# Start-up rebalancing of the weight splitting across the scalar, Pool and Vector engines, with warm-up matmuls ahead of the input transposes

A Trainium2 kernel in raw Bass, reviewed for correctness before it was run.

## The reference

~~~python
import jax, jax.numpy as jnp
from jax import lax
import numpy as np
D_MODEL = 1024
BATCH = 1
SEQ = 512
DEPTH = 1
CHUNK = 64
Q_BLOCK = 64
ROPE_THETA = 500000.0
EPS = 1e-6
A_HEADS = 8
A_HEAD_DIM = 64
A_WIDTH = A_HEADS * A_HEAD_DIM
IDX_HEADS = 16
IDX_DIM = 64
TOPK_MAX = 256
B_HEADS = 4
B_HEAD_DIM = 128
B_WIDTH = B_HEADS * B_HEAD_DIM
CONV_WIDTH = 4
IN_SIZES = (
    A_WIDTH, A_WIDTH, A_WIDTH, A_WIDTH,
    IDX_HEADS * IDX_DIM, IDX_DIM, IDX_HEADS,
    B_WIDTH, B_WIDTH, B_WIDTH, B_WIDTH, B_WIDTH,
    B_HEADS, B_HEADS,
    D_MODEL, D_MODEL,
)
N_IN = sum(IN_SIZES)
kernel_name = 'hybrid_dsa_mlstm_gated_merge'
def rmsnorm(x, g):
    x32 = x.astype(jnp.float32)
    y = x32 * lax.rsqrt(jnp.mean(x32 * x32, axis=-1, keepdims=True) + EPS)
    return (y * g.astype(jnp.float32)).astype(x.dtype)
def head_norm(x, g):
    shp = x.shape
    x32 = x.astype(jnp.float32).reshape(shp[:-1] + (B_HEADS, B_HEAD_DIM))
    mu = jnp.mean(x32, axis=-1, keepdims=True)
    var = jnp.mean(jnp.square(x32 - mu), axis=-1, keepdims=True)
    y = ((x32 - mu) * lax.rsqrt(var + EPS)).reshape(shp)
    return (y * g.astype(jnp.float32)).astype(x.dtype)
def partial_rope(x, pos):
    d = x.shape[-1]
    rd = d // 4
    half = rd // 2
    inv = ROPE_THETA ** (-(jnp.arange(half, dtype=jnp.float32) * 2.0 / rd))
    ang = pos.astype(jnp.float32)[:, None] * inv[None, :]
    cos = jnp.cos(ang)[:, None, :]
    sin = jnp.sin(ang)[:, None, :]
    x32 = x.astype(jnp.float32)
    x1, x2, rest = x32[..., :half], x32[..., half:rd], x32[..., rd:]
    out = jnp.concatenate([x1 * cos - x2 * sin, x1 * sin + x2 * cos, rest], axis=-1)
    return out.astype(x.dtype)
def causal_conv(u, w, b):
    K = w.shape[0]
    S = u.shape[1]
    up = jnp.pad(u, ((0, 0), (K - 1, 0), (0, 0)))
    return sum(up[:, j:j + S] * w[j] for j in range(K)) + b
def dsa_attention(q, k, v, qi, ki, wi, k_sel):
    Bsz, S, H, Dh = q.shape
    nblk = S // Q_BLOCK
    kchunk = jnp.arange(S) // CHUNK
    ki32 = ki.astype(jnp.float32)
    def blocks(a):
        return jnp.moveaxis(a.reshape((Bsz, nblk, Q_BLOCK) + a.shape[2:]), 1, 0)
    qpos = jnp.arange(S).reshape(nblk, Q_BLOCK)
    def one_block(args):
        q_b, qi_b, wi_b, pos_b = args
        s_idx = jnp.einsum('bthd,bsd->bths', qi_b.astype(jnp.float32), ki32) * (IDX_DIM ** -0.5)
        score = jnp.einsum('bth,bths->bts', wi_b.astype(jnp.float32), jax.nn.relu(s_idx))
        qchunk = pos_b // CHUNK
        admissible = kchunk[None, :] <= qchunk[:, None]
        score = jnp.where(admissible[None], score, -jnp.inf)
        _, idx = lax.top_k(score, k_sel)
        valid = (idx // CHUNK) <= qchunk[None, :, None]
        k_g = jax.vmap(lambda kb, ib: kb[ib])(k, idx)
        v_g = jax.vmap(lambda vb, ib: vb[ib])(v, idx)
        logits = jnp.einsum('bthd,btjhd->bthj', q_b.astype(jnp.float32),
                            k_g.astype(jnp.float32)) * (Dh ** -0.5)
        logits = jnp.where(valid[:, :, None, :], logits, -jnp.inf)
        p = jax.nn.softmax(logits, axis=-1)
        out = jnp.einsum('bthj,btjhd->bthd', p, v_g.astype(jnp.float32))
        return out.astype(q.dtype)
    out = lax.map(one_block, (blocks(q), blocks(qi), blocks(wi), qpos))
    return jnp.moveaxis(out, 0, 1).reshape(Bsz, S, H * Dh)
def mlstm_chunkwise(q, k, v, log_i, log_f):
    Bsz, H, S, dk = q.shape
    dv = v.shape[-1]
    nc = S // CHUNK
    def to_chunks(a):
        a = a.astype(jnp.float32)
        return jnp.moveaxis(a.reshape((Bsz, H, nc, CHUNK) + a.shape[3:]), 2, 0)
    xs = (to_chunks(q), to_chunks(k), to_chunks(v), to_chunks(log_i), to_chunks(log_f))
    causal = jnp.tril(jnp.ones((CHUNK, CHUNK), dtype=bool))
    def step(carry, xc):
        C, n, m = carry
        qc, kc, vc, li, lf = xc
        b = jnp.cumsum(lf, axis=-1)
        D = jnp.where(causal, b[..., :, None] - b[..., None, :] + li[..., None, :], -jnp.inf)
        m_inter = b + m[..., None]
        m_t = jnp.maximum(m_inter, jnp.max(D, axis=-1))
        w_inter = jnp.exp(m_inter - m_t)
        P = jnp.exp(D - m_t[..., None])
        s_qk = jnp.einsum('bhtd,bhsd->bhts', qc, kc) * P
        num = (w_inter[..., None] * jnp.einsum('bhtd,bhde->bhte', qc, C)
               + jnp.einsum('bhts,bhse->bhte', s_qk, vc))
        den = w_inter * jnp.einsum('bhtd,bhd->bht', qc, n) + jnp.sum(s_qk, axis=-1)
        h = num / jnp.maximum(jnp.abs(den), jnp.exp(-m_t))[..., None]
        b_L = b[..., -1]
        g = b_L[..., None] - b + li
        m_new = jnp.maximum(b_L + m, jnp.max(g, axis=-1))
        decay = jnp.exp(b_L + m - m_new)
        wk = jnp.exp(g - m_new[..., None])
        C_new = decay[..., None, None] * C + jnp.einsum('bhs,bhsd,bhse->bhde', wk, kc, vc)
        n_new = decay[..., None] * n + jnp.einsum('bhs,bhsd->bhd', wk, kc)
        return (C_new, n_new, m_new), h
    init = (jnp.zeros((Bsz, H, dk, dv), jnp.float32),
            jnp.zeros((Bsz, H, dk), jnp.float32),
            jnp.zeros((Bsz, H), jnp.float32))
    _, hs = lax.scan(step, init, xs)
    return jnp.moveaxis(hs, 0, 2).reshape(Bsz, H, S, dv)
def setup_inputs(seed: int = 0) -> dict:
    key = jax.random.key(seed)
    ks = jax.random.split(key, 12)
    f32 = jnp.float32
    x = jax.random.normal(ks[0], (BATCH, SEQ, D_MODEL), f32)
    norm_g = 1.0 + 0.05 * jax.random.normal(ks[1], (DEPTH, D_MODEL), f32)
    w_in = jax.random.normal(ks[2], (DEPTH, D_MODEL, N_IN), f32) * D_MODEL ** -0.5
    conv_w = jax.random.normal(ks[3], (DEPTH, CONV_WIDTH, 2 * B_WIDTH), f32) * CONV_WIDTH ** -0.5
    conv_b = 0.02 * jax.random.normal(ks[4], (DEPTH, 2 * B_WIDTH), f32)
    b_igate = 0.1 * jax.random.normal(ks[5], (DEPTH, B_HEADS), f32)
    b_fgate = 3.0 + 3.0 * jax.random.uniform(ks[6], (DEPTH, B_HEADS), f32)
    head_norm_g = 1.0 + 0.05 * jax.random.normal(ks[7], (DEPTH, B_WIDTH), f32)
    w_branch_a = jax.random.normal(ks[8], (DEPTH, A_WIDTH, D_MODEL), f32) * A_WIDTH ** -0.5
    w_branch_b = jax.random.normal(ks[9], (DEPTH, B_WIDTH, D_MODEL), f32) * B_WIDTH ** -0.5
    w_out = jax.random.normal(ks[10], (DEPTH, D_MODEL, D_MODEL), f32) * D_MODEL ** -0.5
    final_norm_g = 1.0 + 0.05 * jax.random.normal(ks[11], (D_MODEL,), f32)
    return {'x': x, 'norm_g': norm_g, 'w_in': w_in, 'conv_w': conv_w, 'conv_b': conv_b,
            'b_igate': b_igate, 'b_fgate': b_fgate, 'head_norm_g': head_norm_g,
            'w_branch_a': w_branch_a, 'w_branch_b': w_branch_b, 'w_out': w_out,
            'final_norm_g': final_norm_g}
def reference(x, norm_g, w_in, conv_w, conv_b, b_igate, b_fgate, head_norm_g,
              w_branch_a, w_branch_b, w_out, final_norm_g):
    Bsz, S, _ = x.shape
    pos = jnp.arange(S)
    k_sel = min(TOPK_MAX, S // 4)
    offsets = np.cumsum(IN_SIZES)[:-1]
    for l in range(DEPTH):
        h = rmsnorm(x, norm_g[l])
        (a_q, a_k, a_v, a_z, i_q, i_k, i_w,
         b_q, b_k, b_v, b_z, b_o, b_i, b_f, g_a, g_b) = jnp.split(h @ w_in[l], offsets, axis=-1)
        q_a = partial_rope(a_q.reshape(Bsz, S, A_HEADS, A_HEAD_DIM), pos)
        k_a = partial_rope(a_k.reshape(Bsz, S, A_HEADS, A_HEAD_DIM), pos)
        v_a = a_v.reshape(Bsz, S, A_HEADS, A_HEAD_DIM)
        q_i = partial_rope(i_q.reshape(Bsz, S, IDX_HEADS, IDX_DIM), pos)
        k_i = partial_rope(i_k[:, :, None, :], pos)[:, :, 0]
        w_i = i_w * IDX_HEADS ** -0.5
        o_a = dsa_attention(q_a, k_a, v_a, q_i, k_i, w_i, k_sel)
        y_a = (o_a * jax.nn.silu(a_z)) @ w_branch_a[l]
        qk_b = jax.nn.silu(causal_conv(jnp.concatenate([b_q, b_k], axis=-1), conv_w[l], conv_b[l]))
        q_b, k_b = jnp.split(qk_b, 2, axis=-1)
        def heads(t):
            return t.reshape(Bsz, S, B_HEADS, B_HEAD_DIM).transpose(0, 2, 1, 3)
        log_i = (b_i + b_igate[l]).astype(jnp.float32).transpose(0, 2, 1)
        log_f = jax.nn.log_sigmoid((b_f + b_fgate[l]).astype(jnp.float32)).transpose(0, 2, 1)
        cell = mlstm_chunkwise(heads(q_b), heads(k_b) * B_HEAD_DIM ** -0.5, heads(b_v), log_i, log_f)
        cell = cell.transpose(0, 2, 1, 3).reshape(Bsz, S, B_WIDTH).astype(x.dtype)
        h_b = head_norm(jax.nn.sigmoid(b_o) * cell, head_norm_g[l])
        y_b = (h_b * jax.nn.silu(b_z)) @ w_branch_b[l]
        merged = jax.nn.sigmoid(g_a) * y_a + jax.nn.sigmoid(g_b) * y_b
        x = x + merged @ w_out[l]
    return rmsnorm(x, final_norm_g)
_drawn_inputs = setup_inputs
def setup_inputs(seed=0):
    import zlib
    import numpy as np
    out = dict(_drawn_inputs(seed))
    spreads = {}
    factors = {'conv_b': 8.0, 'b_igate': 8.0, 'head_norm_g': 3.752}
    for name, (base, spread) in spreads.items():
        noise = np.random.default_rng([zlib.crc32(name.encode()), seed]).standard_normal(out[name].shape)
        drawn = base * np.exp(spread * noise) if base else spread * noise
        out[name] = __import__('jax').numpy.asarray(drawn.astype(out[name].dtype))
    for name, factor in factors.items():
        out[name] = (out[name] * factor).astype(out[name].dtype)
    return out
~~~

## The kernel before

This version passed the check below.

Parts that the change does not touch are left out, as marked.

~~~python
from contextlib import ExitStack
import concourse.bass as bass
from concourse import mybir
ALU = mybir.AluOpType
ACT = mybir.ActivationFunctionType
F32 = mybir.dt.float32
F32R = mybir.dt.float32r
P = 128
D_MODEL = 1024
SEQ = 512
CHUNK = 64
EPS = 1e-6
A_HEADS, A_DIM = 8, 64
IDX_HEADS, IDX_DIM = 16, 64
B_HEADS, B_DIM = 4, 128
CONV_WIDTH = 4
TOPK = min(256, SEQ // 4)
ROPE_THETA = 500000.0
ROT = A_DIM // 4
HALF = ROT // 2
WIDTH = 512
TILES = SEQ // P
KT = D_MODEL // P
KW = WIDTH // P
SIZES = (("aq", 512), ("ak", 512), ("av", 512), ("az", 512), ("iq", 1024), ("ik", 64), ("iw", 16),
         ("bq", 512), ("bk", 512), ("bv", 512), ("bz", 512), ("bo", 512), ("bi", 4), ("bf", 4),
         ("ga", 1024), ("gb", 1024))
COL = {}
N_IN = 0
for _name, _size in SIZES:
    COL[_name] = N_IN
    N_IN += _size
SMALL_A = IDX_DIM + IDX_HEADS
SMALL = SMALL_A + 2 * B_HEADS
GROUPS = ("iq0", "iq1", "aq", "ak", "bq", "bk", "bv", "av", "bo", "bz", "az")
GROUP_COL = {"iq0": COL["iq"], "iq1": COL["iq"] + WIDTH, **{n: COL[n] for n in GROUPS[2:]}}
CHAN_GROUPS = ("bq", "bk")
UNITS = [("small", 0)] + [(g, j) for g in GROUPS for j in ((3, 2, 1) if g in ("iq0", "iq1") else range(TILES))]
UNIT = {u: n for n, u in enumerate(UNITS)}
N_IQ = 6
STAGED = [u for u in UNITS if u[0] in ("iq0", "iq1", "aq", "ak")]
SLOT = 1024
N_SMALL_SLOTS = 1
GATE0 = N_SMALL_SLOTS + 4 * len(GROUPS)
OUT0 = GATE0 + 3 * KT
N_SLOTS = OUT0 + KT
DVE_SLOTS = (0, OUT0 + 2, OUT0 + 4, OUT0 + 6, OUT0 + 7)
RAW = 3
LAST_PLACE = OUT0 + KT - 2
LATE0 = OUT0 + KT - 3
SPLIT = 7
RELUS = 2
def group_slot(g):
    return N_SMALL_SLOTS + 4 * GROUPS.index(g)
SCORES = [(i, h) for i in (3, 2, 1) for h in range(IDX_HEADS)]
ATTN = [(i, h) for i in range(TILES) for h in range(A_HEADS)]
def first_quarter(g):
    return 4 * [u[0] for u in UNITS].index(g)
def score_place(s):
    return first_quarter("iq1") + 4 + (4 * s) // 5
def attn_place(s):
    return first_quarter("bo") + 7 + s
SPLIT_AT = {attn_place(A_HEADS * i - 6) if i else attn_place(-3): i for i in range(TILES)}
def plan():
    at = {}
# ... lines 66 to 99 left out
SIDE, FIRST = plan()
OUT_UNITS = [(i, s, slice(s * WIDTH, (s + 1) * WIDTH)) for i in range(TILES) for s in range(2)][:-1] + \
    [(TILES - 1, 1, slice(WIDTH, WIDTH + WIDTH // 2)), (TILES - 1, 2, slice(WIDTH + WIDTH // 2, 2 * WIDTH))]
LAST_SIDE = ("out_a_chan", TILES - 1)
RING_OF = {"small_tok": "tr", "ik_chan": "tr", "gate_rows": "tr", "gate_cols": "tr", "stage_chan": "tr",
# ... lines 105 to 122 left out
BANK, BEFORE, ORDER = fills()
OUT_ORDER = sorted([("out_a_chan", j) for j in range(TILES)] + [("out_b_chan", j) for j in range(TILES)],
                   key=ORDER.get)
ROUNDS = TOPK // 8
# ... lines 127 to 139 left out
TOPK_AT = round_plan()
NO_KEY = -3.0e38
TAKEN = -3.3e38
BETWEEN = -3.15e38
MASKED = -1.0e30
def hybrid_kernel(nc, x, norm_g, w_in, conv_w, conv_b, b_igate, b_fgate, head_norm_g,
                  w_branch_a, w_branch_b, w_out, final_norm_g, ident_d, rope_d, out):
    ctx = ExitStack()
    with ctx:
        def sem(name):
            return ctx.enter_context(nc.semaphore(name))
# ... lines 151 to 219 left out
        PACKED = P * TILES * (TILES + 1) // 2
# ... lines 221 to 226 left out
        score = at("score", [P, 3, WIDTH], F32, z_b)
        mask0 = score[:, 0, 2 * P:3 * P]
        x_tok = at("x_tok", [P, TILES, D_MODEL], F32, z_c)
        small_chan = at("small_chan", [SMALL, SEQ], F32, z_c)
# ... lines 231 to 264 left out
        w_last = [at("w_last_hi", [P, SLOT], F32R, z_a), at("w_last_lo", [P, SLOT], F32R, z_a + 4096)]
        y_tok = at("y_tok", [P, 2, D_MODEL], F32, z_hlo)
        y_norm = at("y_norm", [P, 2, D_MODEL], F32, z_hlo + 8192)
        square = at("square", [P, 2, WIDTH], F32, z_g1)
        pj = [ctx.enter_context(nc.psum_tensor(f"pj{b}", [P, WIDTH], F32)) for b in range(2)]
        tr = [ctx.enter_context(nc.psum_tensor(f"tr{b}", [P, WIDTH], F32)) for b in range(2)]
        qb = [ctx.enter_context(nc.psum_tensor(f"qb{b}", [P, WIDTH], F32)) for b in range(2)]
        ob = [ctx.enter_context(nc.psum_tensor(f"ob{b}", [P, WIDTH], F32)) for b in range(2)]
        start_banks = [pj[0], pj[1], tr[0], tr[1], qb[0], qb[1], ob[0], ob[1]]
        BANKS = {"tr": tr, "q": qb, "o": ob}
        x_in = [sem(f"x_in{j}") for j in range(TILES)]
        const_in = sem("const_in")
        late_in = sem("late_in")
        norm_row_in = sem("norm_row_in")
        final_row_in = sem("final_row_in")
        x_again_in = sem("x_again_in")
        raw_in = [sem(f"raw_in{r}") for r in range(RAW + N_SLOTS - LATE0)]
        hi_made = sem("hi_made")
        lo_by_pool = sem("lo_by_pool")
        lo_by_dve = sem("lo_by_dve")
        slot_used = sem("slot_used")
        x_squared = sem("x_squared")
        x_root = sem("x_root")
        x_scaled = sem("x_scaled")
        x_turned = sem("x_turned")
        h_hi_made = sem("h_hi_made")
        h_lo_made = sem("h_lo_made")
        unit_full = sem("unit_full")
        unit_out = sem("unit_out")
        side_done = sem("side_done")
        small_copied = sem("small_copied")
        ik_ready = sem("ik_ready")
        ik_hi_made = sem("ik_hi_made")
        ik_lo_made = sem("ik_lo_made")
        v_ones_made = sem("v_ones_made")
        rows_read = sem("rows_read")
        gate_in = sem("gate_in")
# ... lines 302 to 354 left out
        act_step = sem("act_step")
        pool_step = sem("pool_step")
        block = ctx.enter_context(nc.Block())
        def slot_pos(n):
            if n < GATE0:
                return n % SPLIT
            if n < OUT0:
                return (GATE0 + 3 * ((n - GATE0) // 3 % 2) + (n - GATE0) % 3) % SPLIT
            if n == LAST_PLACE:
                return SPLIT
            return (n - OUT0 + GATE0 + 6 - (n > LAST_PLACE)) % SPLIT
        def split_slot(n):
            p = slot_pos(n)
            return (w_last[0][:, :], w_last[1][:, :]) if p == SPLIT else (w_hi[:, p, :], w_lo[:, p, :])
        def raw_place(n):
            return n % RAW if n < LATE0 else RAW + n - LATE0
        def raw_slot(n):
            return w_raw[:, n % RAW, :] if n < LATE0 else w_late[n - LATE0][:, :]
        def slot_before(n):
            for m in range(n - 1, -1, -1):
                if slot_pos(m) == slot_pos(n):
                    return m
            return None
        def out_bank(m):
            return (len(UNITS) + 2 * KT + m) % 2
        def wait_lo(eng, n):
            if n in DVE_SLOTS:
                eng.wait_ge(lo_by_dve, DVE_SLOTS.index(n) + 1)
            else:
                eng.wait_ge(lo_by_pool, sum(1 for m in range(n + 1) if m not in DVE_SLOTS))
        def remainder(eng, n):
            eng.wait_ge(hi_made, n + 1)
            m = slot_size(n)
            hi, lo = split_slot(n)
            eng.tensor_tensor(lo[:, 0:m], raw_slot(n)[:, 0:m], hi[:, 0:m].bitcast(F32), ALU.subtract).then_inc(lo_by_dve if n in DVE_SLOTS else lo_by_pool, 1)
        def slot_size(n):
            return KT * SMALL if n == 0 else SLOT
        def bank_of(job):
            return BANKS[RING_OF[job[0]]][BANK[job]]
        def wait_full(eng, job):
            eng.wait_ge(side_done, ORDER[job] + 1)
        def wait_read(eng, job):
            kind = job[0]
            if kind == "small_tok":
                eng.wait_ge(small_copied, 1)
            elif kind == "ik_chan":
                eng.wait_ge(ik_lo_made, 1)
            elif kind == "gate_rows":
                eng.wait_ge(rows_read, 2 - job[1])
            elif kind == "gate_cols":
# ... lines 405 to 424 left out
            else:
                eng.wait_ge(o_lo, OUT_ORDER.index(job) + 1)
        def wait_unit_read(eng, u):
            if u >= len(UNITS) + 2 * KT:
# ... lines 429 to 431 left out
            elif UNITS[u] in STAGED:
                eng.wait_ge(rotated, STAGED.index(UNITS[u]) + 1)
            elif UNITS[u][0] in CHAN_GROUPS:
                eng.wait_ge(conv_done, u - UNIT[("bq", 0)] + 1)
# ... lines 436 to 441 left out
        def wait_slot_used(eng, n):
            if n < N_SMALL_SLOTS:
                eng.wait_ge(unit_full, 1)
            elif n < GATE0:
# ... lines 446 to 448 left out
                else:
                    eng.wait_ge(unit_full, max(u for u, v in enumerate(UNITS) if v[0] == GROUPS[g]) + 1)
            elif n < OUT0:
                c, q = divmod(n - GATE0, 3)
                if q < 2:
# ... lines 454 to 483 left out
        def _(sp):
# ... lines 485 to 490 left out
            def load(n):
                r = raw_place(n)
                if RAW <= n < LATE0:
                    wait_lo(sp, n - RAW)
                raw = raw_slot(n)
                if n == 0:
                    small = raw[:, 0:KT * SMALL].rearrange("p (k n) -> p k n", n=SMALL)
                    sp.dma_start(small[:, :, 0:SMALL_A], w_in_k[:, :, COL["ik"]:COL["ik"] + SMALL_A])\
                        .then_inc(raw_in[r], 16)
                    sp.dma_start(small[:, :, SMALL_A:SMALL], w_in_k[:, :, COL["bi"]:COL["bi"] + 2 * B_HEADS])\
                        .then_inc(raw_in[r], 16)
                elif n < GATE0:
                    g, q = divmod(n - N_SMALL_SLOTS, 4)
                    c = GROUP_COL[GROUPS[g]]
                    sp.dma_start(raw.rearrange("p (k n) -> p k n", n=WIDTH),
                                 w_in_k[:, 2 * q:2 * q + 2, c:c + WIDTH]).then_inc(raw_in[r], 16)
                elif n < OUT0:
                    c, q = divmod(n - GATE0, 3)
                    dst = raw.rearrange("p (k n) -> p k n", n=P)
                    if q < 2:
                        col = COL["ga" if q == 0 else "gb"] + c * P
                        sp.dma_start(dst, w_in_k[:, :, col:col + P]).then_inc(raw_in[r], 16)
                    else:
                        sp.dma_start(dst[:, 0:KW, :], wa_k[:, :, c * P:(c + 1) * P]).then_inc(raw_in[r], 16)
                        sp.dma_start(dst[:, KW:2 * KW, :], wb_k[:, :, c * P:(c + 1) * P]).then_inc(raw_in[r], 16)
                else:
                    k = n - OUT0
                    sp.dma_start(raw, w_out[k * P:(k + 1) * P, :]).then_inc(raw_in[r], 16)
            for n in range(LATE0):
                if n == OUT0:
                    wait_full(sp, LAST_SIDE)
                    for late in range(LATE0, N_SLOTS):
# ... lines 523 to 530 left out
                if n == group_slot("bo"):
                    sp.wait_ge(relu_used, len(SCORES))
                    sp.dma_start(norm_b_row[:, :], head_norm_g.partition_broadcast(P)).then_inc(norm_row_in, 16)
            wait_slot_used(sp, OUT0 - 2)
            sp.dma_start(x_again[:, :, :], x_t).then_inc(x_again_in, 16)
            sp.wait_ge(branch_full, 2 * KT)
            sp.dma_start(final_row[:, :], final_norm_g.partition_broadcast(P)).then_inc(final_row_in, 16)
            out_t = out.rearrange("(t p) d -> p t d", p=P)
            for i in range(TILES):
                sp.wait_ge(y_scaled, i + 1)
                sp.dma_start(out_t[:, i, 0:WIDTH], y_norm[:, i % 2, 0:WIDTH]).then_inc(stored[i % 2], 16)
            for b in range(2):
                sp.wait_ge(stored[b], 32 * TILES // 2)
        def raw_count(n):
            def dmas(m):
                return 2 if m == 0 or (GATE0 <= m < OUT0 and (m - GATE0) % 3 == 2) else 1
            return 16 * sum(dmas(m) for m in range(n + 1) if raw_place(m) == raw_place(n))
        @block.gpsimd
        def _(pool):
            pool.memset(one_col[:, :], 1.0)
            pool.memset(eps_col[:, 0:1], EPS)
            pool.memset(eps_col[:, 1:2], 4 * EPS).then_inc(eps_made, 1)
            pool.memset(mask0, 0.0).then_inc(pool_step, 1)
            pool.wait_ge(pool_step, 1)
            pool.memset(mask0[0:CHUNK, CHUNK:P], MASKED)
            def side(p):
                if p == first_quarter("bo") + 4:
                    wait_full(pool, ("pv_b", B_HEADS - 1, TILES - 1))
                    pool.wait_ge(lo_by_pool, sum(1 for m in range(group_slot("bz") + 2) if m not in DVE_SLOTS))
                    for e in range(2):
                        other = slice((1 - e) * A_DIM, (2 - e) * A_DIM)
                        pool.memset(q_lo[other, :, e, :, :].bitcast(F32), 0.0).then_inc(q_lo_zeroed, 1)
                        pool.wait_ge(q_lo_zeroed, e + 1)
                for job in SIDE.get(p, []):
                    if job[0] == "qk_b":
                        h, j = job[1:]
                        e = h * TILES + j
                        pool.wait_ge(decay_made, e + 1)
                        d = decay[:, e % 2, 0:P]
                        pool.affine_select(out=d, in_=d, compare_op=ALU.is_ge, fill=0.0, base=0,
                                           pattern=[[1, P]], channel_multiplier=-1).then_inc(decay_cut, 1)
            for n in range(N_SMALL_SLOTS, N_SMALL_SLOTS + 4):
                remainder(pool, n)
            for u, (g, j) in enumerate(UNITS):
                if slots_quarter(u) < 0:
                    for n in unit_slots(u):
                        remainder(pool, n)
                for q in range(4):
                    side(4 * u + q)
                    if q == slots_quarter(u):
                        for n in unit_slots(u):
                            remainder(pool, n)
                if (g, j) == ("bq", 0):
                    wait_full(pool, ("score", len(SCORES) - 1))
                    pool.memset(v_b[:, :, :, B_DIM:B_DIM + 1], 1.0).then_inc(v_ones_made, 1)
                if g == "bz":
                    if j == 0:
                        pool.wait_ge(norm_row_in, 16)
                    pool.wait_ge(zt_made, j + 1)
                    pool.tensor_tensor(gated[:, j % 2, :], gated[:, j % 2, :], norm_b_row[:, :], ALU.mult)\
                        .then_inc(zg_scaled, 1)
            for c in range(KT):
                for n in range(GATE0 + 3 * (c + 1), GATE0 + 3 * (c + 2)):
                    if n not in DVE_SLOTS:
                        remainder(pool, n)
                if c == KT - 1:
                    for n in range(OUT0 + 3, N_SLOTS):
                        if n not in DVE_SLOTS:
                            remainder(pool, n)
                pool.wait_ge(m_hi_made, c + 1)
                pool.tensor_tensor(m_lo[:, c, :], prod[:, c % 2, 0, :], m_hi[:, c, :].bitcast(F32), ALU.subtract)\
                    .then_inc(m_lo_made, 1)
        @block.scalar
        def _(act):
# ... lines 605 to 613 left out
            for j in range(TILES):
                act.wait_ge(x_in[j], 16)
                act.activation(x_norm[:, j, :], x_tok[:, j, :], ACT.Square, accum_out=sumsq[:, j:j + 1])\
                    .then_inc(x_squared, 1)
                act.wait_ge(x_squared, j + 1)
                act.activation(rstd[:, j:j + 1], sumsq[:, j:j + 1], ACT.Sqrt, bias=eps_col[:, 0:1],
                               scale=1.0 / D_MODEL).then_inc(x_root, 1)
            def round_slot(n):
                act.wait_ge(raw_in[raw_place(n)], raw_count(n))
                if n == LAST_PLACE:
                    act.wait_ge(branch_full, 2 * KT - 1)
                elif slot_before(n) is not None:
                    wait_slot_used(act, slot_before(n))
                m = slot_size(n)
                act.activation(split_slot(n)[0][:, 0:m], raw_slot(n)[:, 0:m], ACT.Copy).then_inc(hi_made, 1)
            round_slot(0)
            act.wait_ge(const_in, 32)
            for k in range(KT):
                act.wait_ge(x_turned, k + 1)
                act.activation(h_hi[:, k, :], start_banks[k][:, :], ACT.Copy, scale=norm_col[:, k:k + 1])\
                    .then_inc(h_hi_made, 1)
                if k in (1, 4, 7):
                    round_slot(1 + k // 3)
            round_slot(4)
            def job_side(job):
                kind = job[0]
                if kind == "ik_chan":
                    wait_full(act, job)
                    act.activation(ik_hi[:, :], bank_of(job)[:, :], ACT.Copy).then_inc(ik_hi_made, 1)
                elif kind == "small_tok":
                    act.wait_ge(gate_in, 1)
                    link(act.activation(gate_t[:, :, :], gate_t[:, :, :], ACT.Exp, scale=-1.0))
                    act.activation(gate_t[:, :, :], gate_t[:, :, :], ACT.Ln, bias=one_col[:, 0:1])\
                        .then_inc(gate_ln, 1)
                elif kind == "gate_cols":
                    act.wait_ge(gate_tok_made, 1)
                    act.activation(en_m[:, :, :], gate_tok[:, 1, :, :], ACT.Exp).then_inc(en_made, 1)
                elif kind == "stage_chan" and STAGED[job[1]][0] == "aq":
                    j = STAGED[job[1]][1]
                    wait_full(act, job)
                    act.activation(q_a[:, :, j * P:(j + 1) * P],
# ... lines 655 to 701 left out
            def evacuate(u):
                g, j = UNITS[u]
                src = pj[u % 2]
                done = unit_out
                act.wait_ge(unit_full, u + 1)
                if g == "small":
                    act.activation(small_chan[:, :], src[0:SMALL, :], ACT.Copy).then_inc(done, 1)
                elif g in ("iq0", "iq1", "aq", "ak"):
                    n = STAGED.index((g, j))
                    if n >= 2:
                        old = ("stage_chan", n - 2)
# ... lines 713 to 729 left out
                else:
                    n = 4 * ("bo", "bz", "az").index(g) + j
                    if 2 <= n < 2 + TILES:
                        act.wait_ge(bo_scaled, n - 1)
# ... lines 734 to 760 left out
            for u, (g, j) in enumerate(UNITS):
                if slots_quarter(u) < 0:
                    for n in unit_slots(u):
                        round_slot(n)
                for q in range(4):
                    if q == 3:
# ... lines 767 to 771 left out
                    if q == slots_quarter(u):
                        for n in unit_slots(u):
                            round_slot(n)
                    if q == 3 and UNITS[u - 1][0] in CHAN_GROUPS:
                        b = UNITS[u - 1][1] + (0 if UNITS[u - 1][0] == "bq" else B_HEADS)
# ... lines 777 to 783 left out
            for c in range(KT):
                for n in range(GATE0 + 3 * (c + 1), GATE0 + 3 * (c + 2)):
                    round_slot(n)
                for s in range(2):
                    if c == KT - 1:
                        round_slot(OUT0 + 3 + s)
                    u = len(UNITS) + 2 * c + s
                    act.wait_ge(unit_full, u + 1)
                    if c >= 2:
                        act.wait_ge(sig_used, 2 * (c - 2) + s + 1)
                    if c == 0 and s == 0:
                        act.wait_ge(gated_made, 2 * TILES)
                    act.activation(sig[:, c % 2, s, :], pj[u % 2][:, :], ACT.Sigmoid).then_inc(sig_made, 1)
                    if c == 0 and s == 0:
                        job_side(LAST_SIDE)
                if c == KT - 1:
                    for n in range(OUT0 + 5, N_SLOTS):
                        round_slot(n)
                act.wait_ge(merged, c + 1)
                act.activation(m_hi[:, c, :], prod[:, c % 2, 0, :], ACT.Copy).then_inc(m_hi_made, 1)
# ... lines 804 to 823 left out
        def _(dve):
            steps = [0]
            def link(ins):
                steps[0] += 1
                ins.then_inc(dve_step, 1)
                dve.wait_ge(dve_step, steps[0])
            for j in range(TILES):
                dve.wait_ge(x_root, j + 1)
                link(dve.reciprocal(rstd[:, j:j + 1], rstd[:, j:j + 1]))
                dve.tensor_scalar(x_norm[:, j, :], x_tok[:, j, :], rstd[:, j:j + 1], None, ALU.mult)\
                    .then_inc(x_scaled, 1)
            remainder(dve, 0)
            dve.wait_ge(const_in, 32)
            for k in range(KT):
                dve.wait_ge(h_hi_made, k + 1)
                dve.scalar_tensor_tensor(out=h_lo[:, k, :], in0=start_banks[k][:, :], scalar=norm_col[:, k:k + 1],
                                         in1=h_hi[:, k, :].bitcast(F32), op0=ALU.mult, op1=ALU.subtract)\
                    .then_inc(h_lo_made, 1)
            dve.wait_ge(late_in, 16 * 5)
            def rotate_from_bank(dst, src, cos, sin):
                heads = src.rearrange("p h (a d) -> p h a d", d=HALF)
                dve.tensor_tensor(heads[:, :, 2:4, :], heads[:, :, 1::-1, :],
                                  sin.rearrange("p h (a d) -> p h a d", d=HALF), ALU.mult)
                link(dve.tensor_tensor(dst[..., 0:ROT], src[..., 0:ROT], cos, ALU.mult))
                return dve.tensor_tensor(dst[..., 0:ROT], src[..., ROT:2 * ROT], dst[..., 0:ROT], ALU.add)
            def rotate(dst, src, tmp, cos, sin):
                link(dve.tensor_tensor(tmp[..., 0:HALF], src[..., HALF:ROT], sin[..., 0:HALF], ALU.mult))
                link(dve.tensor_tensor(tmp[..., HALF:ROT], src[..., 0:HALF], sin[..., HALF:ROT], ALU.mult))
                link(dve.tensor_tensor(dst[..., 0:ROT], src[..., 0:ROT], cos, ALU.mult))
                return dve.tensor_tensor(dst[..., 0:ROT], dst[..., 0:ROT], tmp, ALU.add)
            def absolute(dst, src):
                return dve.scalar_tensor_tensor(out=dst, in0=src, scalar=-1.0, in1=src, op0=ALU.mult, op1=ALU.max)
            def small(job):
                wait_full(dve, job)
                dve.tensor_copy(small_tok[:, :, :],
                                bank_of(job)[:, 0:TILES * SMALL].rearrange("p (t n) -> p t n", n=SMALL))\
                    .then_inc(small_copied, 1)
# ... lines 861 to 895 left out
            def score_step(job):
# ... lines 897 to 909 left out
                if h == IDX_HEADS - 1:
                    dve.wait_ge(relu_used, s + 1)
                    link(dve.memset(score[0:CHUNK, i - 1, w - CHUNK:w], NO_KEY))
            def top_round(i, r):
                w = (i + 1) * P
# ... lines 915 to 917 left out
                if r == ROUNDS - 1:
                    link(dve.tensor_scalar(acc, acc, BETWEEN, MASKED, ALU.is_gt, ALU.mult))
            def conv(b):
                u = UNIT[("bq", 0)] + b
                dve.wait_ge(unit_out, u + 1)
                for t in range(CONV_WIDTH - 1):
                    late = CONV_WIDTH - 1 - t
                    acc = conv_acc[:, b % 2, late:SEQ]
                    ins = dve.scalar_tensor_tensor(
                        out=acc, in0=pj[u % 2][:, 0:SEQ - late],
                        scalar=conv_w_col[:, b, t:t + 1], in1=acc, op0=ALU.mult, op1=ALU.add)
                    if t < CONV_WIDTH - 2:
# ... lines 930 to 933 left out
            def job_side(job):
# ... lines 935 to 965 left out
                elif kind == "qk_a":
                    s = job[1]
                    i, h = ATTN[s]
                    w = (i + 1) * P
                    mask = mask0 if i == 0 else score[:, i - 1, 0:w]
                    wait_full(dve, job)
                    if s >= 2:
# ... lines 973 to 995 left out
                elif kind in ("out_a_chan", "out_b_chan"):
                    j = job[1]
                    n = OUT_ORDER.index(job)
                    hi, lo = (oa_hi, oa_lo) if kind == "out_a_chan" else (ob_hi, ob_lo)
                    dve.wait_ge(o_hi, n + 1)
# ... lines 1001 to 1017 left out
            def unit(u):
                g, j = UNITS[u]
                if g in ("iq0", "iq1", "aq", "ak"):
                    n = STAGED.index((g, j))
                    dve.wait_ge(unit_out, u + 1)
                    st = stage[:, n % 2, :].rearrange("p (h d) -> p h d", d=A_DIM)
                    src = pj[u % 2][:, :].rearrange("p (h d) -> p h d", d=A_DIM)
                    cos = rope[:, j, 0, :].unsqueeze(1).to_broadcast([P, A_HEADS, ROT])
                    sin = rope[:, j, 1, :].unsqueeze(1).to_broadcast([P, A_HEADS, ROT])
# ... lines 1027 to 1040 left out
                elif g in ("bz", "az"):
                    n = 4 * ("bo", "bz", "az").index(g) + j
                    m = n - 4
                    dve.wait_ge(gate_t_made, n + 1)
# ... lines 1045 to 1047 left out
                    ins = dve.scalar_tensor_tensor(out=ring, in0=gate_ring[n % 2][:, :], scalar=1.0,
                                                   in1=pj[u % 2][:, :], op0=ALU.add, op1=ALU.mult)
                    ins.then_inc(zt_made, 1)
                    if g == "bz":
# ... lines 1052 to 1076 left out
                    dve.tensor_tensor(ring, ring, o_a[:, j, :], ALU.mult).then_inc(gated_made, 1)
            for u in range(len(UNITS)):
                for q in range(4):
                    p = 4 * u + q
                    if p in SPLIT_AT:
                        split_queries(SPLIT_AT[p])
                    for job in SIDE.get(p, []):
                        job_side(job)
                    for i, r in TOPK_AT.get(p, []):
                        top_round(i, r)
                    if q == 0 and u > 0:
                        unit_rest(u - 1)
                unit(u)
            unit_rest(len(UNITS) - 1)
            for c in range(KT):
                if c == 0:
                    job_side(LAST_SIDE)
                if c == KT - 1:
                    for n in DVE_SLOTS[1:3]:
                        remainder(dve, n)
                for s in range(2):
                    n = 2 * c + s
                    u = len(UNITS) + n
                    if c == KT - 1 and s == 1:
                        remainder(dve, OUT0 + 6)
                    wait_unit_read(dve, u)
                    dve.wait_ge(branch_full, n + 1)
                    if c >= 2:
                        dve.wait_ge(m_lo_made, c - 1)
                    bank = (qb if s == 0 else ob)[c % 2]
                    dve.tensor_tensor(prod[:, c % 2, s, :], bank[:, :], sig[:, c % 2, s, :], ALU.mult)\
                        .then_inc(sig_used, 1)
                dve.wait_ge(sig_used, 2 * c + 2)
                dve.tensor_tensor(prod[:, c % 2, 0, :], prod[:, c % 2, 0, :], prod[:, c % 2, 1, :], ALU.add)\
                    .then_inc(merged, 1)
            remainder(dve, OUT0 + 7)
            dve.wait_ge(x_again_in, 16)
            dve.wait_ge(final_row_in, 16)
            for m, (i, piece, cols) in enumerate(OUT_UNITS):
# ... lines 1116 to 1123 left out
                if piece == 0 and i >= 2:
                    dve.wait_ge(y_scaled, i - 1)
                    dve.wait_ge(y_scaled_act, i - 1)
                    dve.wait_ge(stored[i % 2], 32)
                dve.tensor_tensor(y_tok[:, i % 2, cols], pj[out_bank(m)][:, 0:width], x_again[:, i, cols], ALU.add)\
                    .then_inc(y_added, 1)
                dve.wait_ge(y_added, m + 1)
# ... lines 1131 to 1133 left out
                    dve.wait_ge(y_root, i + 1)
                    dve.reciprocal(out_rstd[:, i:i + 1], out_rstd[:, i:i + 1]).then_inc(y_rstd, 1)
                    dve.wait_ge(y_rstd, i + 1)
                    dve.wait_ge(y_gained, m + 1)
                    dve.tensor_scalar(y_norm[:, i % 2, 0:WIDTH], y_norm[:, i % 2, 0:WIDTH], out_rstd[:, i:i + 1], None,
                                      ALU.mult).then_inc(y_scaled, 1)
        @block.tensor
        def _(pe):
            def three(bank, a, b, first, last):
                (a_hi, a_lo), (b_hi, b_lo) = a, b
                pe.matmul(bank, a_hi, b_hi, start=first, stop=False)
                pe.matmul(bank, a_hi, b_lo, start=False, stop=False)
                return pe.matmul(bank, a_lo, b_hi, start=False, stop=last)
            def w_part(n, a, b):
                hi, lo = split_slot(n)
                return hi[:, a:b], lo[:, a:b]
            def h_part(k, a, b):
                return h_hi[:, k, a:b], h_lo[:, k, a:b]
            pe.wait_ge(const_in, 32)
            for j in range(TILES):
                pe.wait_ge(x_scaled, j + 1)
                for k in range(KT):
                    ins = pe.transpose(start_banks[k][:, j * P:(j + 1) * P], x_norm[:, j, k * P:(k + 1) * P], ident[:, :])
                    if j == TILES - 1:
                        ins.then_inc(x_turned, 1)
            def side(job):
                kind = job[0]
                bank = bank_of(job)
                if BEFORE[job] is not None:
                    wait_read(pe, BEFORE[job])
                if kind == "small_tok":
                    wait_unit_read(pe, 0)
                    for j in range(TILES):
                        ins = pe.transpose(bank[:, j * SMALL:(j + 1) * SMALL], small_chan[:, j * P:(j + 1) * P],
                                           ident[0:SMALL, 0:SMALL])
                elif kind == "ik_chan":
                    pe.wait_ge(ik_ready, 1)
# ... lines 1171 to 1189 left out
                elif kind == "score":
# ... lines 1191 to 1195 left out
                    if s in (0, 8, 24, 40):
                        wait_read(pe, ("stage_chan", STAGED.index(("iq0" if h < 8 else "iq1", i))))
                    queries = iq_parts[:, h % 2, h // 2, (i - 1) * P:i * P]
                    pe.matmul(bank[:, 0:w], queries, ik_hi[:, 0:w], start=True, stop=False)
                    ins = pe.matmul(bank[:, 0:w], queries, ik_lo[:, 0:w], start=False, stop=True)
                elif kind == "decay_rows":
                    h = job[1]
                    one_head = head_row[:, h:h + 1].to_broadcast([B_HEADS, P])
                    pe.matmul(bank[:, :], one_head, neg_m_hi[:, :], start=True, stop=False)
                    ins = pe.matmul(bank[:, :], one_head, neg_m_lo[:, :], start=False, stop=True)
                elif kind == "qk_b":
                    h, j = job[1:]
                    if j == 0:
                        pe.wait_ge(qk_b_ready, 2 * B_HEADS if h == 0 else 1)
                    ins = pe.matmul(bank[:, 0:SEQ - j * P], qk_b[:, B_HEADS + h, j * P:(j + 1) * P],
                                    qk_b[:, h, j * P:SEQ], start=True, stop=True)
                elif kind == "pv_b":
                    h, i = job[1:]
# ... lines 1214 to 1221 left out
                elif kind == "qk_a":
# ... lines 1223 to 1231 left out
                    e, b = h % 2, h // 2
                    pe.matmul(bank[:, 0:w], q_twice[:, i % 2, e, b, :], k_parts[:, e, b, 0:w], start=True, stop=False)
                    ins = pe.matmul(bank[:, 0:w], q_lo[:, i % 2, e, b, :], k_parts[:, e, b, 0:w], start=False, stop=True)
                elif kind == "probs_chan":
                    s = job[1]
# ... lines 1237 to 1246 left out
                elif kind in ("out_a_chan", "out_b_chan"):
                    pe.wait_ge(gated_made, OUT_ORDER.index(job) + 1)
                    ring = gated[:, OUT_ORDER.index(job) % 2, :]
                    for b in range(KW):
                        ins = pe.transpose(bank[:, b * P:(b + 1) * P], ring[:, b * P:(b + 1) * P], ident[:, :])
                ins.then_inc(side_done, 1)
            for u, (g, j) in enumerate(UNITS):
                bank = pj[u % 2]
                if u >= 2:
                    wait_unit_read(pe, u - 2)
# ... lines 1257 to 1282 left out
            for c in range(KT):
                for s in range(2):
# ... lines 1285 to 1288 left out
                    for k in range(KT):
                        ins = three(pj[u % 2][:, :], w_part(n, k * P, (k + 1) * P), h_part(k, 0, SEQ), k == 0, k == KT - 1)
                    ins.then_inc(unit_full, 1)
                    if c == 0 and s == 0:
# ... lines 1293 to 1305 left out
            for m, (i, piece, cols) in enumerate(OUT_UNITS):
                wait_unit_read(pe, len(UNITS) + 2 * KT + m - 2)
                t = slice(i * P, (i + 1) * P)
                bank = pj[out_bank(m)][:, 0:cols.stop - cols.start]
                for k in range(KT):
                    if m == 0:
                        pe.wait_ge(m_lo_made, k + 1)
                        wait_lo(pe, OUT0 + k)
                    ins = three(bank, (m_hi[:, k, t], m_lo[:, k, t]), w_part(OUT0 + k, cols.start, cols.stop),
                                k == 0, k == KT - 1)
                ins.then_inc(unit_full, 1)
_INS = ["x", "norm_g", "w_in", "conv_w", "conv_b", "b_igate", "b_fgate", "head_norm_g",
# ... lines 1318 to 1324 left out
def kernel(**inputs):
# ... lines 1326 to 1330 left out
    def give(name, a):
        arrays[name] = a
        args.append(nc.dram_tensor(name, a.shape, mybir.dt.from_np(a.dtype), kind="ExternalInput").ap())
# ... lines 1334 to 1344 left out
    args.append(nc.dram_tensor("out_0", (SEQ, D_MODEL), F32, kind="ExternalOutput").ap())
# ... lines 1346 to 1349 left out
~~~

## The change

The change shortens the start of the kernel. Pool now rounds weight slots 1 and 2 itself, and the Vector engine takes the remainder of slot 4, so the scalar engine can run through the `h_hi` evacuations without interleaved rounding. A short run of throwaway matmuls on `mask0` keeps the PE busy before `x_norm` is ready, so that its clock is already raised when the transposes and projections begin. The semaphore counts for rounded and remainder slots are re-derived from `POOL_ROUNDS` and `DVE_SLOTS`.

~~~diff
--- before.py
+++ after.py
@@ -43,9 +43,11 @@
 N_SMALL_SLOTS = 1
 GATE0 = N_SMALL_SLOTS + 4 * len(GROUPS)
 OUT0 = GATE0 + 3 * KT
 N_SLOTS = OUT0 + KT
-DVE_SLOTS = (0, OUT0 + 2, OUT0 + 4, OUT0 + 6, OUT0 + 7)
+POOL_ROUNDS = (1, 2)
+WARM = 13
+DVE_SLOTS = (0, 4, OUT0 + 2, OUT0 + 4, OUT0 + 6, OUT0 + 7)
 RAW = 3
 LAST_PLACE = OUT0 + KT - 2
 LATE0 = OUT0 + KT - 3
 SPLIT = 7
@@ -279,8 +281,9 @@
         final_row_in = sem("final_row_in")
         x_again_in = sem("x_again_in")
         raw_in = [sem(f"raw_in{r}") for r in range(RAW + N_SLOTS - LATE0)]
         hi_made = sem("hi_made")
+        hi_by_pool = sem("hi_by_pool")
         lo_by_pool = sem("lo_by_pool")
         lo_by_dve = sem("lo_by_dve")
         slot_used = sem("slot_used")
         x_squared = sem("x_squared")
@@ -382,9 +385,12 @@
                 eng.wait_ge(lo_by_dve, DVE_SLOTS.index(n) + 1)
             else:
                 eng.wait_ge(lo_by_pool, sum(1 for m in range(n + 1) if m not in DVE_SLOTS))
         def remainder(eng, n):
-            eng.wait_ge(hi_made, n + 1)
+            if n in POOL_ROUNDS:
+                eng.wait_ge(hi_by_pool, POOL_ROUNDS.index(n) + 1)
+            else:
+                eng.wait_ge(hi_made, sum(1 for m in range(n + 1) if m not in POOL_ROUNDS))
             m = slot_size(n)
             hi, lo = split_slot(n)
             eng.tensor_tensor(lo[:, 0:m], raw_slot(n)[:, 0:m], hi[:, 0:m].bitcast(F32), ALU.subtract).then_inc(lo_by_dve if n in DVE_SLOTS else lo_by_pool, 1)
         def slot_size(n):
@@ -551,9 +557,9 @@
             pool.memset(eps_col[:, 0:1], EPS)
             pool.memset(eps_col[:, 1:2], 4 * EPS).then_inc(eps_made, 1)
             pool.memset(mask0, 0.0).then_inc(pool_step, 1)
             pool.wait_ge(pool_step, 1)
-            pool.memset(mask0[0:CHUNK, CHUNK:P], MASKED)
+            pool.memset(mask0[0:CHUNK, CHUNK:P], MASKED).then_inc(pool_step, 1)
             def side(p):
                 if p == first_quarter("bo") + 4:
                     wait_full(pool, ("pv_b", B_HEADS - 1, TILES - 1))
                     pool.wait_ge(lo_by_pool, sum(1 for m in range(group_slot("bz") + 2) if m not in DVE_SLOTS))
@@ -569,9 +575,13 @@
                         d = decay[:, e % 2, 0:P]
                         pool.affine_select(out=d, in_=d, compare_op=ALU.is_ge, fill=0.0, base=0,
                                            pattern=[[1, P]], channel_multiplier=-1).then_inc(decay_cut, 1)
             for n in range(N_SMALL_SLOTS, N_SMALL_SLOTS + 4):
-                remainder(pool, n)
+                if n in POOL_ROUNDS:
+                    pool.wait_ge(raw_in[raw_place(n)], raw_count(n))
+                    pool.tensor_copy(split_slot(n)[0], raw_slot(n)).then_inc(hi_by_pool, 1)
+                if n not in DVE_SLOTS:
+                    remainder(pool, n)
             for u, (g, j) in enumerate(UNITS):
                 if slots_quarter(u) < 0:
                     for n in unit_slots(u):
                         remainder(pool, n)
@@ -631,10 +641,9 @@
             for k in range(KT):
                 act.wait_ge(x_turned, k + 1)
                 act.activation(h_hi[:, k, :], start_banks[k][:, :], ACT.Copy, scale=norm_col[:, k:k + 1])\
                     .then_inc(h_hi_made, 1)
-                if k in (1, 4, 7):
-                    round_slot(1 + k // 3)
+            round_slot(3)
             round_slot(4)
             def job_side(job):
                 kind = job[0]
                 if kind == "ik_chan":
@@ -838,8 +847,9 @@
                 dve.wait_ge(h_hi_made, k + 1)
                 dve.scalar_tensor_tensor(out=h_lo[:, k, :], in0=start_banks[k][:, :], scalar=norm_col[:, k:k + 1],
                                          in1=h_hi[:, k, :].bitcast(F32), op0=ALU.mult, op1=ALU.subtract)\
                     .then_inc(h_lo_made, 1)
+            remainder(dve, 4)
             dve.wait_ge(late_in, 16 * 5)
             def rotate_from_bank(dst, src, cos, sin):
                 heads = src.rearrange("p h (a d) -> p h a d", d=HALF)
                 dve.tensor_tensor(heads[:, :, 2:4, :], heads[:, :, 1::-1, :],
@@ -1091,9 +1101,9 @@
             for c in range(KT):
                 if c == 0:
                     job_side(LAST_SIDE)
                 if c == KT - 1:
-                    for n in DVE_SLOTS[1:3]:
+                    for n in DVE_SLOTS[2:4]:
                         remainder(dve, n)
                 for s in range(2):
                     n = 2 * c + s
                     u = len(UNITS) + n
@@ -1148,8 +1158,11 @@
                 hi, lo = split_slot(n)
                 return hi[:, a:b], lo[:, a:b]
             def h_part(k, a, b):
                 return h_hi[:, k, a:b], h_lo[:, k, a:b]
+            pe.wait_ge(pool_step, 2)
+            for _ in range(WARM):
+                pe.matmul(pj[1][:, 0:P], mask0, mask0, start=True, stop=True)
             pe.wait_ge(const_in, 32)
             for j in range(TILES):
                 pe.wait_ge(x_scaled, j + 1)
                 for k in range(KT):
~~~

## The check

The check is the build for the chip, then a run in the instruction-level simulator with its race detector on. The run must end, and the outputs must be finite and agree with the reference within bounds. The ways it can end:

A. it passes
B. a data race: two accesses to the same memory (SBUF, PSUM or DRAM) that nothing orders, a PSUM bank conflict among them
C. a semaphore race: a wait that different increments can meet, or an increment or clear that is not ordered with a wait and can change what the wait sees
D. deadlock or hang: instructions wait on each other for ever, whether the build finds the cycle, the simulator stops, or the run times out
E. NaN or inf turns up in an output or on the way
F. wrong values: finite, but they differ from the reference by more than the check allows
G. a read of memory that was never written or still holds another tile's data, or an access out of bounds
H. the build refuses the kernel: no space, an operand or instruction that the hardware rules do not allow, or a check of the builder such as low-precision accumulation
I. the chip stops the program with an error

## The review, before the run

**Warm-up matmuls (least trusted).** `pe.matmul(pj[1][:, 0:P], mask0, mask0, start=True, stop=True)` runs after `pe.wait_ge(pool_step, 2)`. Both memsets have then landed, so nothing unwritten is read and the read cannot race with the second memset.

The values are the doubt. `mask0[0:CHUNK, CHUNK:P]` holds -1e30. For output rows and columns 64..127 the product sums 64 terms of 1e60, which overflows fp32 to inf. The other entries are 0.

No instruction reads that inf. `pj[1]` is `start_banks[1]`, and the transpose for j=0, k=1 overwrites exactly columns 0:128. The scalar engine reads the bank only after `x_turned`, which is raised at j=3. A fresh `start=True` write does not add to old data, so inf cannot reach `h_hi`. It would fail only if the simulator objects to a non-finite matmul result as it is written.

**PSUM order.** The thirteen warm writes and the later transposes are all on the PE. The Trainium skill's page on PSUM says matmuls complete in program order and their writes land in issue order. No other engine touches `pj[1]` before `x_turned`.

**mask0 lifetime.** It is row 0, columns 256:384 of `score`. The i=1 scores use only columns 0:256 of that row. The PE read adds no conflict with a later write.

**pool_step.** Pool is the only incrementer in the code shown. The own-engine wait for 1 comes before the second increment, so the count is 2 exactly when both memsets are done.

**Rounding on Pool.** `raw_count(1)` and `raw_count(2)` are 16 each, on `raw_in[1]` and `raw_in[2]`. The next increment of `raw_in[1]` comes from load 4, which waits for `lo_by_pool` ≥ 1. That follows Pool's copy and remainder of slot 1, so no later DMA can satisfy Pool's wait early. The remainder waits on `hi_by_pool`, which orders Pool's read after its own write. Positions 1 and 2 have no earlier slot, so omitting `wait_slot_used` is correct.

**hi_made.** The scalar engine rounds 0, 3, 4, 5 and so on. The new count gives 1 for slot 0, 2 for slot 3, 3 for slot 4 and n-1 afterwards, which matches that order. All waits on it in the visible code go through `remainder`.

**lo_by_dve and lo_by_pool.** The Vector order is 0, 4, OUT0+2, OUT0+4, OUT0+6, OUT0+7, which is the order of `DVE_SLOTS`. The slice moved correctly to `[2:4]`. Load 7 waits for `lo_by_dve` ≥ 2. Load 8 waits for `lo_by_pool` ≥ 4, from slots 1, 2, 3 and 5. Pool skips slot 4 through `if n not in DVE_SLOTS`. PE code for the first group is not shown. It needs `wait_lo` per slot, as the output loop does, because slot 4 no longer implies slots 1 to 3.

**Deadlock.** Pool's slots 1 and 2 need only their loads. Slot 3 needs load 3, which follows the Vector engine's slot 0. Slot 4 needs load 4 after Pool's slot 1, then the scalar rounding after the `h_hi` loop. `remainder(dve, 4)` comes after all of `h_lo`, and nothing in the `h_hi` loop waits on it. There is no cycle.

**Reuse of split positions.** Slots 8, 9 and 11 reuse positions 1, 2 and 4. Scalar rounding waits for PE use of the old slot, and PE use follows the old remainder. Pool's and the Vector engine's earlier writes are therefore ordered.

**Dtypes and shapes.** The copy is [128, 1024] F32 to F32R. Pool already writes F32R in `remainder`, and `hi + lo` still rebuilds the raw weight. Pool touches no PSUM. A plain F32 matmul of 128×128 fits one bank.

Everything closes by counting except the transient inf, which is overwritten unread, and the hidden PE slot waits.

Chances: A 0.54, B 0.05, C 0.02, D 0.03, E 0.29, F 0.02, G 0.02, H 0.02, I 0.01.

Forecast: A

## The result

The version passed the check.

## An earlier try

An earlier version of this change failed with a data race:

~~~text
RaceCondition: Single-core race (core 0)
READ(w_raw_51) without proper synchronization with prior op WRITE(w_raw_51) that updates raw_in1 to 384, but this READ only waited on raw_in1 >= 368. The prior op is SDMA packets on HWDGE queue of SP (qSPDynamicHW) engines 0,1,2,3,4,5,6,7,8,9,10,11,12,13,14,15 (#92 on engine 0).
Prior Instruction I-300 :  SP DMACopy wait:S[lo_by_pool]>=66 out=[dt.float32@w_raw_51_set+1024:[[3072, 128], [1, 1024]]] in=[dt.float32@in_w_out_set+131072:[[1024, 128], [1, 1024]]] queue=qSPDynamicHW mode=Copy oob_is_err=True cce_op=AluOpType.bypass single_packet=False ant_dge_precooked=True  update:S[raw_in1]+=16
Current Instruction I-2485 : DVE TensorTensor wait:S[hi_made]>=3 out=[dt.float32r@w_lo_53_set+4096:[[7168, 128], [1, 1024]]] in=[dt.float32@w_raw_51_set+1024:[[3072, 128], [1, 1024]], dt.float32@w_hi_52_set+4096:[[7168, 128], [1, 1024]]] op=AluOpType.subtract  update:S[lo_by_dve]++1
~~~

From that version to this one:

~~~diff
--- before.py
+++ after.py
@@ -1096,19 +1096,19 @@
                         top_round(i, r)
                     if q == 0 and u > 0:
                         unit_rest(u - 1)
                 unit(u)
             unit_rest(len(UNITS) - 1)
             for c in range(KT):
                 if c == 0:
                     job_side(LAST_SIDE)
                 if c == KT - 1:
-                    for n in DVE_SLOTS[1:3]:
+                    for n in DVE_SLOTS[2:4]:
                         remainder(dve, n)
                 for s in range(2):
                     n = 2 * c + s
                     u = len(UNITS) + n
                     if c == KT - 1 and s == 1:
                         remainder(dve, OUT0 + 6)
                     wait_unit_read(dve, u)
                     dve.wait_ge(branch_full, n + 1)
                     if c >= 2:
~~~

## Which parts matter

Each of these was run through the same check:

- the change without its part at lines 555 to 555 (from `pool.memset(mask0[0:CHUNK, CHUNK:P], MASKED)`) of the kernel before: deadlocked ("DeadlockException: Deadlock detected! / simulate(): machine quiescent with 73 timeline(s) still parked — deadlock: /   core 0 I-1449: parked on SemWait { wait: SyncWait { sync_type: semaphore, id: 124, ant_name: Some("h_hi_made"), wait_mode: sem_ge_imm, wait_value: Some(1), wait_reg: None }, receive_overhead_ns: 7 }")
- the change without its part at lines 1095 to 1152 (from `for n in DVE_SLOTS[1:3]:`) of the kernel before: failed with a data race ("RaceCondition: Single-core race (core 0) / READ(w_raw_51) without proper synchronization with prior op WRITE(w_raw_51) that updates raw_in1 to 384, but this READ only waited on raw_in1 >= 368. The prior op is SDMA packets on HWDGE queue of SP (qSPDynamicHW) engines 0,1,2,3,4,5,6,7,8,9,10,11,12,13,14,15 (#92 on engine 0). / Prior Instruction I-300 :  SP DMACopy wait:S[lo_by_pool]>=66 out=[dt.float32@w_raw_51_set+1024:[[3072, 128], [1, 1024]]] in=[dt.float32@in_w_out_set+131072:[[1024, 128], [1, 1024]]] queue=qSPDynamicHW mode=Copy oob_is_err=True cce_op=A")

## Why

**Vector remainder order.** `DVE_SLOTS` gained slot 4 at index 1, so the entries after it move up by one, and a slice written in numbers must move with them. In the loop over `c`, `for n in DVE_SLOTS[2:4]:` still picks OUT0+2 and OUT0+4.

With `[1:3]` it would pick 4 and OUT0+2. The earlier try, which differs in that line alone, failed there with a data race. The run without the part at lines 1095 to 1152, a range that also reaches the place of the warm-up matmuls, failed with the same race.

The numbers in the report identify the access. `hi_made>=3` is the new count for slot 4 (slots 0, 3, 4). The `w_lo` offset 4096 is position 4 of 1024 elements, and the raw offset 1024 is place 4 % 3 = 1. With OUT0 = 69, the conflicting load is slot 70: 70 % 3 = 1, the 24th load of that place, so 24 × 16 = 384. The Vector engine was therefore redoing slot 4 late, from a raw buffer already refilled. Slot OUT0+4 would also have had no remainder, but the race came first.

**Warm-up input.** PE waits `pe.wait_ge(pool_step, 2)`. The first increment comes from `pool.memset(mask0, 0.0)`, the second from the corner memset with its new `.then_inc(pool_step, 1)`. Without that second increment the run deadlocked.

In code order, PE's wait stands before the transposes that raise `x_turned`. The scalar engine waits on `x_turned` before it raises `h_hi_made`, and the Vector engine waits on `h_hi_made`. The parked wait for `h_hi_made` ≥ 1 fits this chain. The run also shows that nothing else lifts `pool_step` to 2 in time.

**Warm-up output.** Rows and columns 64..127 of the product sum 64 terms of 1e60, which is beyond fp32. They land in `pj[1][:, 0:P]`. The transpose for j=0, k=1 goes to `start_banks[1][:, 0:P]`, the same columns, later on the same engine, and overwrites them. The scalar engine reads the bank only after `x_turned`, raised at `j == TILES - 1`. A warm-up into these columns placed after the transposes could overwrite transposed data before it is read (not run).

**Pool rounding.** Pool waits `raw_count(1)` = `raw_count(2)` = 16, copies with `.then_inc(hi_by_pool, 1)`, and `remainder` waits on `hi_by_pool` before it reads. Load 4 refills place 1 only after `lo_by_pool` ≥ 1 and load 5 refills place 2 only after 2, so neither the data nor the count changes under Pool. Positions 1 and 2 have no earlier slot to protect.

**Counts.** The scalar engine rounds 0, 3, 4, 5, …, so `hi_made` for slot n from 3 on is n − 1, as the new sum gives. Keeping `hi_made` ≥ n + 1 would ask for two increments too many, and Pool would wait at slot 3 for rounding that has not come (not run). `lo_by_pool` skips 0 and 4, so slot 5 is the fourth. Load 7 waits `lo_by_dve` ≥ 2, met by the early `remainder(dve, 4)`.

**Not settled.** The PE code for the projection groups is not printed. The pass shows no race there, but which wait orders slots 1 to 4 cannot be quoted. No run isolates the Pool rounding, nor any speed gained.

## On a chip

The kernel's code multiplies -1e30 by itself in the warm-up, and nothing shown says how the chip treats an overflowing product that no instruction reads. Nothing shown compares Pool's F32-to-F32R copy on silicon with the scalar engine's, and the speed gain is open too: the Trainium skill's page "TensorE: Matmul & The Clock Gate" puts the clock rise after about 3.4 µs of activity in a free-running window, so whether 13 matmuls suffice needs a chip trace.

## The review in hindsight

The forecast of A was right. What decided it was the recount of all three families of counts after slots changed engines, with "The slice moved correctly to `[2:4]`" as the step that the later evidence confirms: undoing that line brings the race back. The `pool_step` paragraph, "the count is 2 exactly when both memsets are done", is borne out as far as the second increment goes: without it the run deadlocks.

The way of the inf into an output was already closed by the code quoted in the review: the first transposes of `start_banks[1]` overwrite the same columns before any reader. E received 0.29 for a possible objection of the simulator to an unread value, which the wording of E ("or on the way") left open; the pass shows that none was raised. The slice, where a slip really did fail, received one sentence and no consequence: that `[1:3]` would redo slot 4 and skip OUT0+4. The caution about the hidden PE waits was fair.

## What to carry to other kernels

When an entry is inserted into a tuple that orders work between engines, check every slice and index into it as well as the counts derived from it: here a stale slice made one engine redo an early slot from a buffer that had been refilled. When a new consumer waits on a raised semaphore value, find the instruction that supplies the last increment; here, without it, the start-up parked, and the wait the tool prints may be a downstream one. Before scratch output goes into a shared PSUM bank, check that later writes of the same engine overwrite all of its columns rather than add to them, that no reader is released before those writes, and that no accumulation group is open in that bank, since a `start=True` matmul also clears the bank's written-bits on the quadrants it writes.
